# A change to a kernel

A Trainium2 kernel in Tile. Each change is traced through the code before it is run; then its result is given, and at the end why.

## The inputs

From the reference program:

~~~python
D_MODEL = 1024
BATCH = 1
SEQ = 512
DEPTH = 2
MLA_HEADS = 8
MLA_NOPE = 64
MLA_ROPE = 32
MLA_V = 64
Q_LORA = 384
KV_LORA = 256
MLA_WIDTH = MLA_HEADS * MLA_V
DIL_PAIRS = ((128, 1), (512, 4), (2048, 16))
DIL_GROUPS = 3
DIL_HEADS = 8
DIL_HD = 64
DIL_WIDTH = DIL_HEADS * DIL_HD
ROT_DIM = DIL_HD // 4
MIX_WIDTH = MLA_WIDTH + DIL_WIDTH
ROPE_THETA = 500000.0
Q_BLOCK = 128
EPS = 1e-6
IN_SPLITS = (Q_LORA, KV_LORA, MLA_ROPE, MLA_WIDTH, 3 * DIL_GROUPS * DIL_WIDTH, DIL_WIDTH)
IN_WIDTH = Q_LORA + KV_LORA + MLA_ROPE + MLA_WIDTH + 3 * DIL_GROUPS * DIL_WIDTH + DIL_WIDTH
GRID_W = 64
CTX_LEN = 256
N_Q_HEADS = 8
N_KV_HEADS = 2
HEAD_DIM = 64
Q_PER_KV = N_Q_HEADS // N_KV_HEADS
ATTN_WIDTH = N_Q_HEADS * HEAD_DIM
KV_WIDTH = N_KV_HEADS * HEAD_DIM
ROPE_THETA_2 = 10000.0
POOL_WINDOWS = (2, 4, 8, 16)
POOL_GROUP = 128
POOL_WIDTH = POOL_GROUP * len(POOL_WINDOWS)
SG_GROUPS = 4
SG_GROUP_WIDTH = 128
SG_CHUNK = 128
SG_WIDTH = SG_GROUPS * SG_GROUP_WIDTH
CONV_K = 3
def setup_inputs(seed=0):
    out = dict(first_inputs(seed))
    for name, value in second_inputs(seed + 1).items():
        if name != "x":
            out[name + "_2"] = value
    return out
def setup_inputs(seed=0):
    import zlib
    import numpy as np
    out = dict(_drawn_inputs(seed))
    spreads = {}
    factors = {'norm_g': 8.0,
     'q_norm_g': 8.0,
     'kv_norm_g': 8.0,
     'ctx_2': 5.451,
     'q_gain_2': 8.0,
     'k_gain_2': 8.0,
     'sg_gain_2': 4.651,
     'router_g_b_2': 20.897,
     'router_e_b_2': 22.484,
     'sg_b_2': 3.356}
    for name, (base, spread) in spreads.items():
        noise = np.random.default_rng([zlib.crc32(name.encode()), seed]).standard_normal(out[name].shape)
        drawn = base * np.exp(spread * noise) if base else spread * noise
        out[name] = __import__('jax').numpy.asarray(drawn.astype(out[name].dtype))
    for name, factor in factors.items():
        out[name] = (out[name] * factor).astype(out[name].dtype)
    return out
~~~

## The kernel

This version passes the check below. Parts that the changes do not touch are left out, as marked.

~~~python
from itertools import chain, islice, repeat, zip_longest
import ml_dtypes
import numpy as np
import concourse.bass as bass
import concourse.tile as tile
from concourse import mybir
F32 = mybir.dt.float32
F32R = mybir.dt.float32r
BF16 = mybir.dt.bfloat16
I32 = mybir.dt.int32
U32 = mybir.dt.uint32
AF = mybir.ActivationFunctionType
# ... lines 13 to 18 left out
P = 128
# ... lines 20 to 38 left out
def layout(inp):
# ... lines 40 to 46 left out
    for L in range(2):
        wk = _kp(w[L])
        wc.append(_cat([wk[:, :, 0:336], wk[:, :, 336:672]]))
        vs = []
        for half in range(2):
            for g in range(3):
                c0 = 1184 + ((g * 3 + 2) * 8 + 4 * half) * 64
                vs.append(wk[:, :, c0 : c0 + 256])
        wv.append(_cat(vs))
        qs = []
        for hp in range(4):
            for t, g in QK_ORDER:
                qs.append(wk[:, :, _dil_cols(g, t, hp)])
        wqk.append(_cat(qs))
        gs = []
        for c0 in (672, 5792):
            for hp in range(4):
                gs.append(wk[:, :, c0 + hp * P : c0 + (hp + 1) * P])
        wg.append(_cat(gs))
# ... lines 66 to 68 left out
        for half in range(2):
            cols = [h * 96 + 64 + half * 16 + j for h in range(8) for j in range(16)]
            ms.append(uq[:, :, cols])
        for half in range(2):
            cols = [h * 128 + 64 + d for h in range(4 * half, 4 * half + 4) for d in range(64)]
            ms.append(ukv[:, :, cols])
        for hp in range(4):
            cols = [h * 96 + d for h in (2 * hp, 2 * hp + 1) for d in range(64)]
            ms.append(uq[:, :, cols])
            cols = [h * 128 + d for h in (2 * hp, 2 * hp + 1) for d in range(64)]
            ms.append(ukv[:, :, cols])
        wm.append(_cat(ms))
        ok = _kp(f["w_out"][L])
        os_ = []
        for grp in range(4):
            for n in range(2):
                os_.append(ok[:, 2 * grp : 2 * grp + 2, n * 512 : (n + 1) * 512])
        wo.append(_cat(os_))
# ... lines 87 to 124 left out
    for key in ("even_w_out_2", "odd_w_out_2"):
        ok = _kp(f[key][0])
        mo.append(_cat([
# ... lines 128 to 137 left out
    for L in range(2):
        for e in range(16):
            gk, uk, dk = _kp(f["w_gate_2"][L, e]), _kp(f["w_up_2"][L, e]), _kp(f["w_down_2"][L, e])
            gu = np.concatenate([gk, uk], axis=2)
            me.append(_cat([gu, dk[:, :, 0:512], dk[:, :, 512:1024]]))
# ... lines 143 to 146 left out
def constants():
# ... lines 148 to 191 left out
    for w in (2, 4, 8, 16):
        ic.append(w / (np.clip(tt + w - w // 2, 0, S) - np.clip(tt - w // 2, 0, S)))
# ... lines 194 to 208 left out
class Phase:
# ... lines 210 to 219 left out
    def __exit__(self, *a):
# ... lines 221 to 223 left out
        for tags in self.groups:
            for tag in tags:
                k.of.pop(tag, None)
# ... lines 227 to 230 left out
class K:
    def __init__(self, tc, ins, sb, ps, dr):
        self.tc, self.nc, self.I, self.sb, self.ps, self.dr = tc, tc.nc, ins, sb, ps, dr
# ... lines 234 to 238 left out
        self.of = {}
# ... lines 240 to 246 left out
    def t(self, shape, tag, bufs, dt=F32):
        pool = self.sb if tag in ("wraw", "whi", "wlo", "cath", "catl") else self.two if tag == "big" else self.of.get(tag, self.pool)
        if TAGS is not None:
            n = int(np.prod(shape[1:])) * (2 if dt == BF16 else 4)
            key = (pool.name, tag)
            TAGS[key] = max(TAGS.get(key, 0), n * bufs)
        return pool.tile(shape, dt, tag=tag, bufs=bufs, name=self.nm(tag))
# ... lines 254 to 273 left out
    def bank(self, tag, dt=F32):
        bufs = {"mm": 3, "s": 2, "pt": 2, "av": 1}[tag]
        return self.ps.tile([P, 512], dt, tag=tag, bufs=bufs, name=self.nm("ps" + tag))
    def raw(self, src, off, n):
        raw = self.t([P, n], "wraw", 4)
        self.nc.sync.dma_start(raw, src[:, off : off + n])
        return raw
    def weights(self, src, off, n, gate=None, raw=None, sub=None, tag=None):
        nc = self.nc
        if raw is None:
            raw = self.raw(src, off, n)
        if gate is not None:
            m = gate.shape[-1]
            r3 = raw.rearrange("p (a b) -> p a b", b=m)
            nc.gpsimd.tensor_tensor(r3, r3, gate.unsqueeze(1).to_broadcast([P, n // m, m]), ALU.mult)
        hi = self.t([P, n], *(tag or ("whi", 3)), F32R)
        lo = self.t([P, n], *(tag or ("wlo", 3)), F32R)
        self.split_to(hi, lo, raw, sub)
        if self.extra is not None:
            for _ in range(self.rate):
                next(self.extra, None)
        return hi, lo
    def mm3(self, out, lhs, rhs, first, last):
        mm = self.nc.tensor.matmul
        mm(out, lhs[0], rhs[0], start=first, stop=False)
        mm(out, lhs[0], rhs[1], start=False, stop=False)
        mm(out, lhs[1], rhs[0], start=False, stop=last)
    def fm(self, w, nk, rhs):
        acc = self.bank("mm")
        for c in range(nk):
            wc = (w[0][:, c * P : (c + 1) * P], w[1][:, c * P : (c + 1) * P])
            self.mm3(acc, wc, rhs[c], c == 0, c == nk - 1)
        return acc
    def copy(self, out, in_):
        self.flip ^= 1
        if self.flip:
            self.nc.scalar.activation(out, in_, AF.Copy)
        else:
            self.nc.vector.tensor_copy(out, in_)
    def rsqrt(self, ss, n, eps=True):
        out = []
        run(self.rsqrt_steps(ss, n, out.append, eps))
# ... lines 316 to 339 left out
    def split_to(self, hi, lo, src, sub=None):
        self.nc.scalar.activation(hi, src, AF.Copy)
        (sub or self.nc.vector).tensor_tensor(lo, src, hi.bitcast(F32), ALU.subtract)
    def transpose_norm(self, xn, hT, i):
        run(self.norm_steps(xn, hT, i))
    def norm_steps(self, xn, hT, i):
        nc = self.nc
        for q in range(2):
            pt = self.bank("pt")
            for j in range(4):
                k = 4 * q + j
                nc.tensor.transpose(pt[:, j * P : (j + 1) * P], xn[:, k * P : (k + 1) * P], self.ident)
            src = pt.rearrange("p (k t) -> p k t", k=4)
            c0 = i * P
            ks = slice(4 * q, 4 * q + 4)
            self.split_to(hT[0][:, ks, c0 : c0 + P], hT[1][:, ks, c0 : c0 + P], src)
# ... lines 356 to 366 left out
def weave(units, fill):
    total, done, j = sum(c for c, _ in fill), 0.0, 0
    for u, unit in enumerate(units):
# ... lines 370 to 374 left out
def block1_layer(k, L, x, hT):
    nc, I, t, fm = k.nc, k.I, k.t, k.fm
# ... lines 377 to 384 left out
    def wc_weights(half):
        return [
            k.weights(I["wc"][L], half * 2688 + k0_ * 336, nk * 336, raw=raws[k0_ // 3] if half == 0 else None,
                      tag=("v4", 10) if half == 0 and k0_ < 6 else None, sub=nc.gpsimd if L and half == 0 else None)
            for k0_, nk in chunks
        ]
    def latents(half, i):
        acc = k.bank("mm")
        for c in range(8):
            w = wc[half][c // 3]
            o = (c % 3) * 336
            k.mm3(acc[:, 0:336], tok(c, slice(i * P, (i + 1) * P)),
                  (w[0][:, o : o + 336], w[1][:, o : o + 336]), c == 0, c == 7)
        dst = cts[i][:, half * 336 : (half + 1) * 336]
        if L and half == 0:
            nc.scalar.activation(dst, acc[:, 0:336], AF.Copy)
# ... lines 401 to 412 left out
    def normal(i, xn):
# ... lines 414 to 416 left out
        elif not L:
            wc.append(wc_weights(0))
    if L:
# ... lines 420 to 426 left out
        def turned(i):
            nc.scalar.activation(us[i], us[i], AF.Copy, scale=rss[i])
            return k.norm_steps(us[i], hT, i)
        with k.tc.manual_schedule(engines={ENG.PE, ENG.SP, ENG.Pool, ENG.Activation, ENG.DVE}):
# ... lines 431 to 448 left out
            wc.append(wc_weights(1))
# ... lines 450 to 457 left out
    def qk(hp):
        out = qks[hp] = {}
        tiles = []
        R = []
        def block(b):
            if b % 4 == 0:
                R.append(t([P, 512], "rope", 3))
            tt, g = QK_ORDER[b]
            acc = fm(k.weights(I["wqk"][L], (hp * 6 + b) * 1024, 1024), 8, hfm)
            if (tt, g) == (1, 0):
# ... lines 468 to 471 left out
                nc.scalar.activation(body, acc, AF.Copy)
            else:
                dst = body = t([P, 512], "qk", 10)
                nc.scalar.activation(
                    dst.rearrange("p (r l) -> p r l", r=4),
                    acc.rearrange("p (l r) -> p r l", r=4),
                    AF.Copy,
# ... lines 479 to 481 left out
            tiles.append(body)
# ... lines 483 to 485 left out
        def rope():
            dil_cs = t([P, 2, 512], "v4", 10)
            nc.sync.dma_start(dil_cs, I["dil_cs"])
            for j in range(2):
# ... lines 490 to 495 left out
                else:
                    for sl, perm in ((slice(0, 32), "p (r l) -> p r l"), (slice(32, 64), "p (r l) -> p l r")):
# ... lines 498 to 504 left out
    def vproj(half):
        vs = vss[half] = {}
        ws = {}
        def tile(g, i):
            if i == 0:
                base = (half * 3 + g) * 2048
                ws[g] = [k.weights(I["wv"][L], base + c * 1024, 1024) for c in range(2)]
                vs[g] = t([P, 4, 256], "v4", 10)
            acc = k.bank("mm")
            sl = slice(i, 512, 4) if g else slice(i * P, (i + 1) * P)
            for c in range(8):
                w, o = ws[g][c // 4], (c % 4) * 256
                k.mm3(acc[:, 0:256], tok(c, sl), (w[0][:, o : o + 256], w[1][:, o : o + 256]), c == 0, c == 7)
            if g:
                nc.scalar.activation(vs[g][:, i, :], acc[:, 0:256], AF.Copy, scale=0.5)
            else:
                for src, dst in ((0, 64), (64, 0)):
                    nc.scalar.activation(vs[g][dst : dst + 64, (i + (src > 0)) % 4, :], acc[src : src + 64, 0:256], AF.Copy, scale=0.5)
        return [(2.6, lambda g=g, i=i: tile(g, i)) for g in (1, 2, 0) for i in range(4)]
    def gate(which, hp):
        def step():
            acc = fm(k.weights(I["wg"][L], (which * 4 + hp) * 1024, 1024), 8, hfm)
# ... lines 527 to 530 left out
    def wout(grp, ws=None):
        ws = ws or []
        def halves(i):
            if not ws:
                ws.extend(k.weights(I["wo"][L], grp * 2048 + n * 1024, 1024) for n in range(2))
            cat = cats[grp]
            for n in range(2):
                acc = k.bank("mm")
                for b in range(2):
                    cs = slice(i * P, (i + 1) * P)
                    w = ws[n]
                    k.mm3(acc, (cat[0][:, b, cs], cat[1][:, b, cs]),
# ... lines 543 to 547 left out
    def proj(hp):
        w = []
        def query():
            w.append(k.weights(I["wm"][L], 1792 + hp * 640, 640, tag=None if hp else ("k0", 2)))
            qa = fm(w[0], 3, cT[0:3])
            for e in range(2):
                h = 2 * hp + e
                q = t([96, 512], "qk", 10)
                nc.scalar.activation(q[0:64, :], qa[e * 64 : e * 64 + 64, :], AF.Copy, scale=-MLA_SCALE)
# ... lines 557 to 559 left out
        def key():
            ka = fm((w[0][0][:, 384:640], w[0][1][:, 384:640]), 2, cT[3:5])
            for e in range(2):
# ... lines 563 to 565 left out
                mq[2 * hp + e].append(kt)
# ... lines 567 to 573 left out
    if len(wc) < 2:
        wc.append(wc_weights(1))
# ... lines 576 to 591 left out
    def latent(b):
        pt = k.bank("pt")
        for i in range(4):
            nc.tensor.transpose(pt[:, i * P : (i + 1) * P], cts[i][:, b * P : (b + 1) * P], ident)
        c_ = t([P, 2, 512], "v4", 10, F32R)
        nc.scalar.activation(c_[:, 0, :], pt, AF.Copy, scale=gs[:, b : b + 1])
        nc.vector.scalar_tensor_tensor(c_[:, 1, :], pt, gs[:, b : b + 1], c_[:, 0, :].bitcast(F32), op0=ALU.mult, op1=ALU.subtract)
        cT.append((c_[:, 0, :], c_[:, 1, :]))
# ... lines 600 to 616 left out
    pt = k.bank("pt")
    for i in range(4):
        nc.tensor.transpose(pt[0:32, i * P : (i + 1) * P], ko[:, i, :], ident)
    krT = t([32, 512], "krT", 1)
    k.copy(krT, pt[0:32, :])
    w1 = k.weights(I["wm"][L], 0, 768)
    w2 = k.weights(I["wm"][L], 768, 1024)
    qx = []
    for b in range(2):
        qx.append(fm((w1[0][:, b * 384 : (b + 1) * 384], w1[1][:, b * 384 : (b + 1) * 384]), 3, cT[0:3]))
# ... lines 627 to 637 left out
    for half in range(2):
        v = t([P, 4, 256], "v4", 10)
        for i in range(4):
            acc = k.bank("mm")
            for c in range(2):
                o = half * 512 + c * 256
                ct = cT[3 + c]
                k.mm3(acc[:, 0:256], (ct[0][:, i * P : (i + 1) * P], ct[1][:, i * P : (i + 1) * P]),
                      (w2[0][:, o : o + 256], w2[1][:, o : o + 256]), c == 0, c == 1)
            nc.scalar.activation(v[:, i, :], acc[:, 0:256], AF.Copy, scale=0.5)
        vm.append(v)
# ... lines 649 to 657 left out
    def scores(u):
# ... lines 659 to 662 left out
        rows = slice(e * 64, e * 64 + 64)
# ... lines 664 to 667 left out
        cs = slice(i * P, (i + 1) * P)
        if not dil:
            q, kt = mq[hh]
            nc.tensor.matmul(sp, q[:, cs], kt, start=True, stop=True)
# ... lines 672 to 674 left out
        else:
# ... lines 676 to 685 left out
            nc.tensor.matmul(sp[:, 256:384], q1[rows, cs], k1[rows, cs], start=True, stop=True)
            nc.tensor.matmul(sp[:, 384:512], q2[rows, cs], k2[rows, cs], start=True, stop=True)
# ... lines 688 to 691 left out
    def transposed(u):
        h, i = u // 4, u % 4
        hd = heads[h]
        pt = k.bank("pt")
        for j in range(4):
            nc.tensor.transpose(pt[:, j * P : (j + 1) * P], hd.pr[i][:, j * P : (j + 1) * P], ident)
# ... lines 698 to 701 left out
        k.copy(dst, pt.rearrange("p (j q) -> p j q", j=4))
    def values(h):
        dil, hh = h // 8, h % 8
        e, hp = hh % 2, hh // 2
        rows = slice(e * 64, e * 64 + 64)
# ... lines 707 to 732 left out
        if e == 1:
# ... lines 734 to 743 left out
            k.split_to(cat[0][:, hp % 2, :], cat[1][:, hp % 2, :], sg)
# ... lines 745 to 766 left out
    for w, fill in enumerate(fills):
# ... lines 768 to 770 left out
    if L:
        k.kvw = [k.weights(I["ew"], c * 1024, 1024) for c in range(2)]
    w3 = wout(3, [k.weights(I["wo"][L], 6144 + n * 1024, 1024, tag=("v4", 10) if n else None) for n in range(2)])
# ... lines 774 to 781 left out
def adaln(k, rows):
    nc, I, t = k.nc, k.I, k.t
# ... lines 784 to 792 left out
    for L in range(2):
# ... lines 794 to 802 left out
        for j in (*range(16, 48), *range(16)):
            if L == 0 and j == 0:
                sC = cond("c_ctx")
            w = t([P, D], "wraw", 4)
# ... lines 807 to 842 left out
def wout2(k, src, grp, cat, x, g1B):
    ws = [k.weights(src, (grp * 2 + n) * 1024, 1024, gate=g1B[:, n * 512 : (n + 1) * 512]) for n in range(2)]
    def tiles():
        for i in range(4):
            for n in range(2):
                acc = k.bank("mm")
                for b in range(2):
                    cs = slice(i * P, (i + 1) * P)
                    w = ws[n]
                    k.mm3(acc, (cat[0][:, b, cs], cat[1][:, b, cs]),
# ... lines 853 to 857 left out
def token_acc(k, ws, lhs, nk, acc=None, c0=None):
    acc = k.bank("mm") if acc is None else acc
    for c in range(nk) if c0 is None else range(c0, c0 + 4):
        w = ws[c // 4]
        o = (c % 4) * 256
        k.mm3(acc[:, 0:256], lhs(c), (w[0][:, o : o + 256], w[1][:, o : o + 256]), c == 0, c == nk - 1)
    return acc
def tokmajor(k, ws, lhs, nk, dst):
    k.copy(dst, token_acc(k, ws, lhs, nk)[:, 0:256])
def hparts(hT):
    fmv = [(hT[0][:, c, :], hT[1][:, c, :]) for c in range(8)]
    def tok(i):
        sl = slice(i * P, (i + 1) * P)
        return lambda c: (hT[0][:, c, sl], hT[1][:, c, sl])
    return fmv, tok
def ctx_steps(k):
    nc, I, t = k.nc, k.I, k.t
# ... lines 875 to 887 left out
    def project(i):
# ... lines 889 to 892 left out
        acc = token_acc(k, k.kvw, lambda c: (aT[i][0][:, c, :], aT[i][1][:, c, :]), 8)
        nc.scalar.activation(T[:, i, :], acc[:, 0:256], AF.Copy)
# ... lines 895 to 901 left out
    def scale():
        T, rs = Tc["t"], []
        yield from k.rsqrt_steps(Tc["ss"], 4, rs.append)
# ... lines 905 to 908 left out
    def keys():
        T = Tc["t"]
        pt = k.bank("pt")
        for i in range(2):
            nc.tensor.transpose(pt[:, i * P : (i + 1) * P], T[:, i, 0:128], k.ident)
        KcT = t([P, D], "v4", 10)[:, 0:256]
        nc.scalar.activation(KcT, pt[:, 0:256], AF.Copy)
# ... lines 916 to 918 left out
def twice(k, dst, src):
    for half in (slice(0, 64), slice(64, 128)):
        k.nc.scalar.activation(dst[0][half, :], src, AF.Copy)
        k.nc.vector.tensor_tensor(dst[1][half, :], src, dst[0][half, :].bitcast(F32), ALU.subtract)
def even_mixer(k, x, rows):
    nc, I, t = k.nc, k.I, k.t
# ... lines 925 to 949 left out
    def final(i):
        nc.scalar.activation(x[:, i, :], x[:, i, :], AF.Copy, scale=rss[i][:, 0:1])
# ... lines 952 to 968 left out
    def finish(h0, nh):
        hs = slice(h0 * 64, (h0 + nh) * 64)
        for i in range(4):
            sq = t([P, 768], "pr", 3)[:, 0 : nh * 64]
            nc.scalar.activation(sq, T[i][:, hs], AF.Square, scale=0.125)
            v.tensor_reduce(ss[:, h0 * 4 + i * nh : h0 * 4 + (i + 1) * nh], sq.rearrange("p (h d) -> p h d", d=64), AX.X, ALU.add)
            a3 = T[i][:, hs].rearrange("p (h d) -> p h d", d=64)
            nc.gpsimd.tensor_tensor(a3, a3, gB[:, h0 : h0 + nh, :], ALU.mult)
            a5 = T[i][:, hs].rearrange("p (h a b d) -> p h a b d", h=nh, a=2, b=2)
# ... lines 978 to 988 left out
        for i in range(4):
            a3 = T[i][:, hs].rearrange("p (h d) -> p h d", d=64)
            v.tensor_tensor(a3, a3, rs[:, i * nh : (i + 1) * nh].unsqueeze(2).to_broadcast([P, nh, 64]), ALU.mult)
    def normal(i):
        acc = k.bank("mm")
# ... lines 994 to 996 left out
        nc.scalar.activation(T[i][:, 0:128], acc[:, 0:128], AF.Copy)
        nc.scalar.activation(V[:, i, :], acc[:, 128:256], AF.Copy)
    project, scale, keys = k.ctx
    turned = lambda i: k.norm_steps(us[i], hT, i)
    with k.tc.manual_schedule(engines={ENG.PE, ENG.SP, ENG.Pool, ENG.Activation, ENG.DVE}):
# ... lines 1002 to 1025 left out
        ahead = [k.weights(I["ew"], 2048, 1024)]
# ... lines 1027 to 1031 left out
    def query_weights(n):
        ws = ahead + [k.weights(I["ew"], (2 + 2 * n + c) * 1024, 1024) for c in range(len(ahead), 2)]
        ahead.clear()
        return ws
    def query(n, ws):
        for i in range(4):
            tokmajor(k, ws, tok(i), 8, T[i][:, 128 + n * 256 : 128 + (n + 1) * 256])
    pooled, cats = {}, {}
    def pool_weights(b):
        return k.weights(I["ew"], (6 + b) * 1024, 1024)
    def pool_means(b, w=None):
        acc = k.fm(w or pool_weights(b), 8, hfm)
# ... lines 1044 to 1046 left out
        nc.scalar.activation(p[:, 64:576], acc, AF.Copy)
        w = 2 << b
        wp = t([P, 512], *k.v4)
        nc.scalar.activation(wp, acc, AF.Copy, scale=float(w))
# ... lines 1051 to 1062 left out
    def pool_mix(b):
# ... lines 1064 to 1069 left out
        nc.scalar.activation(hi, y, AF.Copy, scale=psc[:, b : b + 1])
        v.scalar_tensor_tensor(lo, y, psc[:, b : b + 1], hi.bitcast(F32), op0=ALU.mult, op1=ALU.subtract)
    def wout(grp):
        tiles = []
        def half(i):
            if i == 0:
                tiles.append(wout2(k, I["mo"][0], grp, cats[grp], x, g1B))
# ... lines 1077 to 1079 left out
    def queries(hp):
        ptq = k.bank("pt")
        for i in range(4):
            nc.tensor.transpose(ptq[:, i * P : (i + 1) * P], T[i][:, (hp + 1) * P : (hp + 2) * P], ident)
        for e in range(2):
            rows_ = slice(e * 64, e * 64 + 64)
            Q = Qs[(hp, e)] = t([P, 512], "Q", 4, F32R)
            nc.scalar.activation(Q[0:64, :], ptq[rows_, :], AF.Copy, scale=-0.125)
            v.scalar_tensor_tensor(Q[64:128, :], ptq[rows_, :], -0.125, Q[0:64, :].bitcast(F32), op0=ALU.mult, op1=ALU.subtract)
    def scores(u):
        hp, i, e = u // 8, u % 8 // 2, u % 2
        g, cs = hp // 2, slice(i * P, (i + 1) * P)
        sx, sc = k.bank("s"), k.bank("mm")
        for part in range(2):
            nc.tensor.matmul(sx, Qs[(hp, e)][:, cs], Kx[g][part], start=part == 0, stop=part == 1)
        for part in range(2):
            nc.tensor.matmul(sc[:, 0:256], Qs[(hp, e)][:, cs], Kc[g][part], start=part == 0, stop=part == 1)
# ... lines 1097 to 1107 left out
    def transposed(u):
        PT = PTs[u] = t([P, 6, P], "PT", 4)
        for nk, o in ((4, 0), (2, 4)):
            pt = k.bank("pt")
            for j in range(nk):
                nc.tensor.transpose(pt[:, j * P : (j + 1) * P], prs[u][:, (o + j) * P : (o + j + 1) * P], ident)
            k.copy(PT[:, o : o + nk, :], pt[:, 0 : nk * P].rearrange("p (j q) -> p j q", j=nk))
    def values(u):
        hp, i = u // 8, u % 8 // 2
        g, cs = hp // 2, slice(i * P, (i + 1) * P)
        if i == 0:
            k.av = k.bank("av")
        for kt in range(6):
            vv = V[:, kt, g * 64 : g * 64 + 64] if kt < 4 else ckv[:, kt * P - 256 + g * 64 : kt * P - 192 + g * 64]
            for e in range(2):
                nc.tensor.matmul(k.av[e * 64 : e * 64 + 64, cs], vv, PTs[u - 1 + e][:, kt, :], start=kt == 0, stop=kt == 5)
        if i == 3:
# ... lines 1125 to 1127 left out
            k.split_to(cat[0][:, hp % 2, :], cat[1][:, hp % 2, :], k.av)
# ... lines 1129 to 1136 left out
    ws = query_weights(1)
    finish(0, 6)
    query(1, ws)
# ... lines 1140 to 1146 left out
    ptx = k.bank("pt")
# ... lines 1148 to 1164 left out
    for w, fill in enumerate(fills):
# ... lines 1166 to 1168 left out
def odd_mixer(k, x, rows):
    nc, I, t = k.nc, k.I, k.t
# ... lines 1171 to 1184 left out
    for n in range(2):
        ws = k.ahead[2 * n : 2 * n + 2]
        if n:
            ws.append(k.weights(I["ow"], 3072, 1024))
        for i in range(4):
            tokmajor(k, ws, tok(i), 8, v[:, i, n * 256 : (n + 1) * 256])
# ... lines 1191 to 1200 left out
    def block(kind, b):
        return k.fm(k.weights(I["ow"], (4 + kind * 4 + b) * 1024, 1024), 8, hfm)
    def conv(b, cat):
        hx = t([P, 512], "qk", 8)
        nc.scalar.activation(hx, block(0, b), AF.Copy)
# ... lines 1206 to 1214 left out
        k.split_to(cat[0][:, b % 2, :], cat[1][:, b % 2, :], zc)
    def spatial(g, cat):
# ... lines 1217 to 1223 left out
        k.split_to(cat[0][:, g % 2, :], cat[1][:, g % 2, :], y)
# ... lines 1225 to 1247 left out
SMALL = ("iota", "tri", "info", "rw", "lg", "sm", "cmp", "rank", "G", "lgr", "gm", "ge", "gsum", "e2", "w1", "w2", "sec", "We", "Ws",
         "Ab", "pos", "pos16", "most", "over", "oh", "row", "spread", "ix", "ws", "vinf", "vpos", "ivx", "ivw",
         "rs_v2", "rs_y2", "rs_h2", "rs_u2")
def moe(k, L, x, rows, out):
    nc, I, t, tc = k.nc, k.I, k.t, k.tc
# ... lines 1253 to 1274 left out
    def turned(i):
        src = ys[i]
        tT = tTs[i] = xgs[i].rearrange("p (c t) -> p c t", c=8)
        for q in range(2):
            pt = k.bank("pt")
            for j in range(4):
                nc.tensor.transpose(pt[:, j * P : (j + 1) * P], src[:, (4 * q + j) * P : (4 * q + j + 1) * P], ident)
            nc.scalar.activation(tT[:, 4 * q : 4 * q + 4, :], pt.rearrange("p (k t) -> p k t", k=4), AF.Copy)
    def logits(i):
# ... lines 1284 to 1286 left out
        nc.scalar.activation(lgr[:, i, :], o, AF.Copy)
# ... lines 1288 to 1290 left out
    def scaled(i, engine):
        engine.tensor_tensor(ys[i], x[:, i, :], A, ALU.mult)
# ... lines 1293 to 1297 left out
    def modulate(i, engine, cs=slice(0, D)):
        if engine is v:
            v.scalar_tensor_tensor(ys[i][:, cs], ys[i][:, cs], rss[i], sh[:, cs], op0=ALU.mult, op1=ALU.add)
        else:
            nc.scalar.activation(ys[i][:, cs], ys[i][:, cs], AF.Copy, scale=rss[i])
            engine.tensor_tensor(ys[i][:, cs], ys[i][:, cs], sh[:, cs], ALU.add)
        if cs.stop == D:
# ... lines 1305 to 1320 left out
        r = rank[:, i, :].rearrange("p (g e) -> p g e", e=4)
        v.tensor_reduce(r, gt, AX.X, ALU.add)
        yield
        v.tensor_scalar(G[:, i, :], rank[:, i, 0:4], 0.0, None, op0=ALU.is_equal)
        yield
        Gb = G[:, i, :].unsqueeze(2).to_broadcast([P, 4, 4])
        v.scalar_tensor_tensor(Ab[:, i, :].rearrange("p (g e) -> p g e", e=4), r[:, 1:5, :], 2.0, Gb, op0=ALU.is_lt, op1=ALU.mult)
        yield
    def before(i):
        o = rt[:, i * 16 : i * 16 + 16]
        for j in range(i):
            nc.tensor.matmul(o, tri[:, P : 2 * P], Ab[:, j, :], start=j == 0, stop=False)
        nc.tensor.matmul(o, tri[:, 0:P], Ab[:, i, :], start=i == 0, stop=True)
    def spots():
        o = rt[:, 0:64].rearrange("p (i e) -> p i e", e=16)
        v.tensor_scalar(pos, Ab, -8192.0, 8192.0, op0=ALU.mult, op1=ALU.add)
        v.tensor_tensor(pos16, pos, o, ALU.add)
        v.tensor_tensor(pos, pos, o, ALU.add)
    def second(i):
        r = rank[:, i, :].rearrange("p (g e) -> p g e", e=4)
        Gb = G[:, i, :].unsqueeze(2).to_broadcast([P, 4, 4])
        v.scalar_tensor_tensor(sec[:, i, :].rearrange("p (g e) -> p g e", e=4), r[:, 1:5, :], 1.0, Gb, op0=ALU.is_equal, op1=ALU.mult)
    def places(dst, e_pos, e_info, c0=0, c1=5):
        oh = t([P, 4, P], "oh", 2, BF16)
        o = dst[:, c0:c1]
        if c0 == 0:
            nc.tensor.matmul(o, tri[:, P : 2 * P], tri[:, 2 * P + 16 : 2 * P + 16 + c1], start=True, stop=False)
        v.tensor_tensor(oh, iota.unsqueeze(1).to_broadcast([P, 4, P]), e_pos.to_broadcast([P, 4, P]), ALU.is_equal)
        for i in range(4):
            nc.tensor.matmul(o, oh[:, i, :], e_info[:, i, c0:c1], start=c0 > 0 and i == 0, stop=i == 3)
    def indices(src, n, nm):
        gi = t([P, n], nm, 5, U32)
        with nc.allow_low_precision(reason="sums of small whole numbers"):
            v.tensor_reduce(gi, src[:, :, 0:2], AX.X, ALU.add)
        return gi
    def slot_weights(src, n, nm):
        ws = t([P, n], nm, 5)
        v.tensor_reduce(ws, src[:, :, 2:5], AX.X, ALU.add)
        return ws
    idx, wts = [], []
    def place(e0, n, c0=0, c1=5):
        pix = rt[:, 64:144].rearrange("p (e c) -> p e c", c=5)
        for e in range(e0, e0 + n):
            places(pix[:, e, :], pos16[:, :, e : e + 1], info[:, :, e, :], c0, c1)
        if c0 == 0:
            gi = indices(pix[:, e0 : e0 + n, :], n, "ix")
            idx.extend(gi[:, j : j + 1] for j in range(n))
        if c1 == 5:
            ws = slot_weights(pix[:, e0 : e0 + n, :], n, "ws")
            wts.extend(ws[:, j : j + 1] for j in range(n))
    def fetch(gi, xg):
        nc.gpsimd.indirect_dma_start(
            out=xg, out_offset=None, in_=tscr, in_offset=bass.IndirectOffsetOnAxis(ap=gi, axis=0),
            bounds_check=S - 1, oob_is_err=False,
        )
        return xg
    wsrc = lambda e: I["me"][L * 16 + e]
    def gate_up(e):
        raw = t([P, 4096], "big" if e % 4 < 2 else "bigm", 2)
        for c2 in range(2):
            hs = slice(c2 * 2048, (c2 + 1) * 2048)
            nc.sync.dma_start(raw[:, hs], wsrc(e)[:, hs])
        return [raw[:, c * 1024 : (c + 1) * 1024] for c in range(4)]
    def transposed(pts):
        xT = (t([P, 8, P], "xTh", 2, F32R), t([P, 8, P], "xTl", 2, F32R))
        for q, pt in enumerate(pts):
            ks = slice(4 * q, 4 * q + 4)
            k.split_to(xT[0][:, ks, :], xT[1][:, ks, :], pt.rearrange("p (k t) -> p k t", k=4))
        return xT
    def turn(xg):
        def banks():
            for q in range(2):
                pt = k.bank("pt")
                for j in range(4):
                    nc.tensor.transpose(pt[:, j * P : (j + 1) * P], xg[:, (4 * q + j) * P : (4 * q + j + 1) * P], ident)
                yield pt
        return transposed(banks())
    raws = [gate_up(e) for e in range(4)]
    raw0 = raws[0]
    pre = []
# ... lines 1401 to 1413 stand in the diff
        logits(0)
        modulate(0, nc.gpsimd)
        k.arrive(1)
        square(2)
        scaled(2, v)
        turned(1)
        k.arrive(1)
        turned(2)
        logits(1)
        modulate(1, nc.gpsimd)
        both(rms(2, 1), route(0))
        modulate(2, v)
        k.arrive(1)
        scaled(3, v)
        square(3)
        logits(2)
        turned(3)
        both(rms(3, 1), route(1))
        modulate(3, v)
        if out is None:
            k.next = brow(k, rows[1], 1, ("cath", 1)), brow(k, rows[1], 0, ("catl", 1))
        logits(3)
        split0(1, nc.gpsimd)
        for i in range(2):
            before(i)
        both(route(2), route(3))
        before(2)
        before(3)
        spots()
        place(0, 1, 0, 2)
        fetch(idx[0], xgs[0])
        split0(2, nc.gpsimd)
        for j in range(4):
            second(j)
        place(1, 3, 0, 2)
        fetch(idx[1], xgs[1])
    def store(y, gi):
        nc.gpsimd.indirect_dma_start(
            out=xbuf, out_offset=bass.IndirectOffsetOnAxis(ap=gi, axis=0), in_=y, in_offset=None,
            bounds_check=S - 1, oob_is_err=False, compute_op=ALU.add,
        )
    def hidden(gu):
        th = t([P, 256], "pr", 2)
        nc.scalar.activation(th, gu[:, 0:256], AF.Tanh, scale=0.5)
        v.scalar_tensor_tensor(th, th, 1.0, gu[:, 0:256], op0=ALU.add, op1=ALU.mult)
        v.tensor_tensor(th, gu[:, 256:512], th, ALU.mult)
        return th
    def up(e):
        xT = turn(fetch(idx[e], xgs[e % 4]) if e > 1 else xgs[e])
        gu = k.bank("s")
        raw = raws[e] if e < len(raws) else gate_up(e)
        for c1 in range(4):
            w = pre[c1] if e == 0 and c1 < 3 else k.weights(None, 0, 1024, raw=raw[c1])
            for cc in range(2):
                c = c1 * 2 + cc
                k.mm3(gu, (xT[0][:, c, :], xT[1][:, c, :]),
# ... lines 1470 to 1489 stand in the diff
            store(y, idx[e])
        return y
    gm, ge, gs = small([P, 4], "gm"), small([P, 4, 4], "ge"), small([P, 4], "gsum")
    e2, w1, w2, Ws = small([P, 4], "e2"), small([P, 4], "w1"), small([P, 4], "w2"), small([P, 4, 16], "Ws")
    def weigh():
        L5 = lg.rearrange("p i (g e) -> p i g e", e=4)
        Gb = G.unsqueeze(3).to_broadcast([P, 4, 4, 4])
        v.tensor_reduce(gm, lg[:, :, 0:4], AX.X, ALU.max)
        v.tensor_tensor(ge, lg[:, :, 0:4], gm.unsqueeze(2).to_broadcast([P, 4, 4]), ALU.subtract)
        nc.scalar.activation(ge, ge, AF.Exp)
        v.tensor_reduce(gs, ge, AX.X, ALU.add)
        v.scalar_tensor_tensor(We, sec, 2.0, Ab, op0=ALU.mult, op1=ALU.subtract)
        Wv = We.rearrange("p i (g e) -> p i g e", e=4)
        v.tensor_tensor(Wv, Wv, L5[:, :, 1:5, :], ALU.mult)
        v.tensor_reduce(e2, We, AX.X, ALU.add)
        nc.scalar.activation(e2, e2, AF.Exp)
        v.scalar_tensor_tensor(gs, e2, 1.0, gs, op0=ALU.add, op1=ALU.mult)
        v.reciprocal(gs, gs)
        v.tensor_scalar(w1, gs, 0.5, None, op0=ALU.mult)
        v.tensor_tensor(w2, w1, e2, ALU.mult)
        v.tensor_tensor(w2, w2, w1, ALU.subtract)
        wide = lambda w: w.unsqueeze(2).to_broadcast([P, 4, 16])
        v.tensor_tensor(We, Ab, wide(w1), ALU.mult)
        v.tensor_tensor(Ws, sec, wide(w2), ALU.mult)
        v.tensor_tensor(We, We, Ws, ALU.add)
        for c in range(2, 4):
            v.tensor_copy(info[:, :, :, c], We)
            v.tensor_tensor(We, We, info[:, :, :, c], ALU.subtract)
        v.tensor_copy(info[:, :, :, 4], We)
    total = k.bank("mm")
    for j in range(4):
        nc.tensor.matmul(total[:, 0:16], tri[:, P : 2 * P], Ab[:, j, :], start=j == 0, stop=j == 3)
    most = small([P, 1], "most")
    v.tensor_reduce(most, total[:, 0:16], AX.X, ALU.max)
    over = small([P, 1], "over", I32)
    v.tensor_scalar(over, most, -float(P), 0.0, op0=ALU.add, op1=ALU.max)
    reg = nc.values_load(over[0:1, 0:1], min_val=0, max_val=S)
    with tc.If(reg > 0):
        spare = t([P, D], "y", 4)
        nc.gpsimd.memset(spare, 0.0)
        weigh()
        with tc.For_i(0, 16, 1) as ev:
            inf = t([P, 4, 5], "vinf", 1, BF16)
            v.tensor_copy(inf, info[:, :, bass.ds(ev, 1), :].rearrange("p i o c -> p i (o c)"))
            for part in range(1, 4):
                ps_ = t([P, 4, 1], "vpos", 1, BF16)
                v.tensor_scalar(ps_, pos[:, :, bass.ds(ev, 1)], -float(P * part), None, op0=ALU.add)
                px = k.bank("mm")
                places(px[:, 0:5], ps_, inf)
                p5 = px[:, 0:5].rearrange("p (e c) -> p e c", c=5)
                gi, wv = indices(p5, 1, "ivx"), slot_weights(p5, 1, "ivw")
                xg = fetch(gi, spare)
                xT = t([P, D], "wraw", 4).rearrange("p (c t) -> p c t", c=8)
                for q in range(2):
                    pt = k.bank("pt")
                    for j in range(4):
                        nc.tensor.transpose(pt[:, j * P : (j + 1) * P], xg[:, (4 * q + j) * P : (4 * q + j + 1) * P], ident)
                    k.copy(xT[:, 4 * q : 4 * q + 4, :], pt.rearrange("p (k t) -> p k t", k=4))
                gu = k.bank("s")
                for c2 in range(4):
                    raw = t([P, 1024], "wraw", 4)
                    nc.sync.dma_start(raw, I["me"][bass.ds(ev + L * 16, 1), :, c2 * 1024 : (c2 + 1) * 1024].rearrange("o p n -> p (o n)"))
                    for cc in range(2):
                        c = c2 * 2 + cc
                        nc.tensor.matmul(gu, xT[:, c, :], raw[:, cc * 512 : (cc + 1) * 512], start=c == 0, stop=c == 7)
                hm = hidden(gu)
# ... lines 1556 to 1562 stand in the diff
                    raw = t([P, 1024], "wraw", 4)
                    o0 = 4096 + n * 1024
                    nc.sync.dma_start(raw, I["me"][bass.ds(ev + L * 16, 1), :, o0 : o0 + 1024].rearrange("o p n -> p (o n)"))
                    acc = k.bank("mm")
                    for c in range(2):
                        nc.tensor.matmul(acc, hs[:, c * P : (c + 1) * P], raw[:, c * 512 : (c + 1) * 512], start=c == 0, stop=c == 1)
                    ns = slice(n * 512, (n + 1) * 512)
# ... lines 1570 to 1575 stand in the diff
            v.tensor_copy(row, idx[15])
            spread = t([P, 4, P], "spread", 1, F32R)
            for i in range(4):
# ... lines 1579 to 1584 stand in the diff
            down(e, hm)
# ... lines 1586 to 1593 stand in the diff
    k.hT = hT = [t([P, 8, 512], "big", 2, F32R) for _ in range(2)]
    A1, sh1 = k.next
    rss.clear()
    us = [t([P, D], "xg", 4) for _ in range(4)]
    def added(i):
        for n in range(2):
            ns = slice(n * 512, (n + 1) * 512)
            acc = k.bank("mm")
            nc.tensor.matmul(acc, spread[:, i, :], yh[:, ns], start=True, stop=False)
            nc.tensor.matmul(acc, spread[:, i, :], yl[:, ns], start=False, stop=True)
            v.tensor_tensor(x[:, i, ns], acc, x[:, i, ns], ALU.add)
            yield
        nc.scalar.activation(t([P, D], "y", 4), x[:, i, :], AF.Square, scale=float(D ** -0.5), accum_out=ss[:, i : i + 1])
        (nc.gpsimd if i else v).tensor_tensor(us[i], x[:, i, :], A1, ALU.mult)
    def normed(i):
        v.scalar_tensor_tensor(us[i], us[i], rss[i], sh1, op0=ALU.mult, op1=ALU.add)
    with tc.manual_schedule(engines={ENG.PE, ENG.Pool, ENG.Activation, ENG.DVE, ENG.SP}):
        k.ahead = [k.weights(I["ow"], c * 1024, 1024) for c in range(2)]
        y = down(15, hm)
        for i in range(4):
            nc.sync.dma_start(x[:, i, :], xbuf[i * P : (i + 1) * P, :])
        yh, yl = t([P, D], "y", 4, F32R), t([P, D], "y", 4, F32R)
        for n in range(2):
            ns = slice(n * 512, (n + 1) * 512)
            k.split_to(yh[:, ns], yl[:, ns], y[:, ns])
        run(added(0))
        run(added(1))
        both(rms(0, 1), added(2))
        normed(0)
        both(rms(1, 1), added(3))
        k.transpose_norm(us[0], hT, 0)
        normed(1)
        both(rms(2, 1), rms(3, 1))
        k.transpose_norm(us[1], hT, 1)
        normed(2)
        k.transpose_norm(us[2], hT, 2)
        normed(3)
        k.ahead.append(k.weights(I["ow"], 2048, 1024))
        k.transpose_norm(us[3], hT, 3)
def body(tc, I, out, stop=None):
    nc = tc.nc
    with (
        tc.tile_pool(name="sb", bufs=1) as sb,
        tc.tile_pool(name="ps", bufs=1, space=PSUM) as ps,
        tc.tile_pool(name="dr", bufs=1, space=DRAM) as dr,
    ):
        k = K(tc, I, sb, ps, dr)
        x = sb.tile([P, 4, D], F32, name="x")
        def dump():
            for i in range(4):
                nc.sync.dma_start(out[i * P : (i + 1) * P, :], x[:, i, :])
        k.ctx_kv = dr.tile([P, 512], F32, name="ctx_kv")
        k.xbuf = dr.tile([S, D], F32, name="xbuf")
        rows = {}
        def tables():
            k.dil_mask = k.pool.tile([P, 4, 512], BF16, name="dil_mask")
            nc.sync.dma_start(k.dil_mask, I["dil_mask"])
            k.mla_cs_tm = k.pool.tile([P, 2, 4, 16], F32, name="mla_cs_tm")
            nc.sync.dma_start(k.mla_cs_tm, I["mla_cs_tm"])
        with k.phase("two"):
            k.two = k.pool
            with tc.manual_schedule(engines={mybir.EngineType.PE, mybir.EngineType.SP}):
                first = Phase(k, "one", (), True)
                late = Phase(k, "late", (LATE,), False, "right")
                first.__enter__()
                late.__enter__()
                hT = [k.t([P, 8, 512], "big", 2, F32R) for _ in range(2)]
                k.rows = rows
                k.extra = adaln(k, rows)
                k.late = tables
                k.gB = k.t([P, D], "v4", 10)
                for i in range(4):
                    nc.sync.dma_start(x[:, i, :], I["x"][i * P : (i + 1) * P, :])
                    if i == 0:
                        k.ident = k.const("ident", [P, P])
                        nc.sync.dma_start(k.gB, I["norm_g"][0:1, :].to_broadcast([P, D]))
                opened = []
                def turn():
                    if not opened:
                        first.close()
                        opened.append(Phase(k, "early", (EARLY,), False).__enter__())
                        k.v4 = ("e4", 7)
                    else:
                        late.close()
                        opened.append(Phase(k, "even", (), True, "right").__enter__())
                k.turn = turn
                for L in range(2):
                    block1_layer(k, L, x, hT)
                    k.late = None
                k.extra = None
                even_mixer(k, x, rows)
                for ph in reversed(opened):
                    ph.close()
            if stop == "h0m":
                return dump()
            with k.phase("moe0", SMALL, ("v4",), ("xg",), ("y",), ("bigm",)):
                moe(k, 0, x, rows, None)
            if stop == "h1":
                return dump()
            with k.phase("odd", ("PT", "gc", "rope", "pr", "qk", "k0"), ("v4",)):
                odd_mixer(k, x, rows)
            if stop == "h1m":
# ... lines 1696 to 1712 left out
~~~

## The check

Each version is built for the chip and then run in the instruction-level simulator with its race detector on. The run must end, and the outputs must be finite and agree with the reference within bounds. A version can fail by a data race, a semaphore race, a deadlock, NaN or inf, wrong values, a read of memory that it has not written, or a refusal by the build. The simulator fills memory that was never written with NaN and refuses most reads of bytes that still belong to an earlier tile. Tile gives a tile its slot at its first write; tiles of one tag take their slots in the order in which the code first writes them, while other ready work may be reordered; a deadlock over slots is found when the kernel is built. The race detector takes semaphore waits and drains, with what follows from them, as order. Queue order serves between TensorE's matmuls and transposes, except in the row-tile case below; on another engine it does not order a compute instruction's write after an earlier compute instruction's read, whatever the distance. It also counts as data races, when nothing orders them, two engines on one PSUM bank and 32-partition quadrant, reads included; two matmuls from different row tiles of one tiling mode into one bank and quadrant; and two Pool instructions in which different Q7 cores both read or both write the same 16 partitions, the cores being counted from each operand's start partition. A wait on an engine's compute instruction covers its earlier compute instructions. Most reads of SBUF or PSUM bytes last written under another tensor's name are refused, padding included.

## Change 1, to the kernel above

~~~diff
--- before.py
+++ after.py
@@ -1401,13 +1401,13 @@
     def split0(c, engine):
         pre.append(k.weights(None, 0, 1024, raw=raw0[c], sub=engine))
     with tc.manual_schedule(engines={ENG.PE, ENG.Pool, ENG.Activation, ENG.DVE}):
-        split0(0, nc.gpsimd)
         k.arrive()
         square(0)
-        scaled(0, nc.gpsimd)
+        scaled(0, v)
         k.arrive()
         square(1)
-        scaled(1, v)
+        scaled(1, nc.gpsimd)
+        split0(0, nc.gpsimd)
         run(rms(0, 2))
         turned(0)
         k.arrive(1)
@@ -1470,20 +1470,23 @@
                       (w[0][:, cc * 512 : (cc + 1) * 512], w[1][:, cc * 512 : (cc + 1) * 512]), c == 0, c == 7)
         hm = hidden(gu)
         return hm
+    downs = []
+    def down_weights(e):
+        for n in range(2):
+            downs.append(k.weights(wsrc(e), 4096 + n * 1024, 1024, sub=nc.gpsimd, tag=None))
     def down(e, hm):
         pt = k.bank("pt")
         for j in range(2):
             nc.tensor.transpose(pt[:, j * P : (j + 1) * P], hm[:, j * P : (j + 1) * P], ident)
-        hs = t([P, 256], "hs", 2)
-        nc.scalar.activation(hs, pt[:, 0:256], AF.Copy)
+        hs = t([P, 256], "hs", 1, F32R), t([P, 256], "hsl", 1, F32R)
+        k.split_to(*hs, pt[:, 0:256])
         y = t([P, D], "y", 4)
-        ws = t([P, 1024], "wraw", 4), t([P, 1024], "wraw", 4)
-        for n, w in enumerate(ws):
-            nc.sync.dma_start(w, wsrc(e)[:, 4096 + n * 1024 : 4096 + (n + 1) * 1024])
-        for n, w in enumerate(ws):
+        for n in range(2):
+            w = downs.pop(0)
             acc = k.bank("mm")
             for c in range(2):
-                nc.tensor.matmul(acc, hs[:, c * P : (c + 1) * P], w[:, c * 512 : (c + 1) * 512], start=c == 0, stop=c == 1)
+                cs = slice(c * 512, (c + 1) * 512)
+                k.mm3(acc, (hs[0][:, c * P : (c + 1) * P], hs[1][:, c * P : (c + 1) * P]), (w[0][:, cs], w[1][:, cs]), c == 0, c == 1)
             ns = slice(n * 512, (n + 1) * 512)
             v.scalar_tensor_tensor(y[:, ns], acc, wts[e], g2B[:, ns], op0=ALU.mult, op1=ALU.mult)
         if e < 15 or out is not None:
@@ -1556,7 +1559,7 @@
                 pt = k.bank("pt")
                 for j in range(2):
                     nc.tensor.transpose(pt[:, j * P : (j + 1) * P], hm[:, j * P : (j + 1) * P], ident)
-                hs = t([P, 256], "hs", 2)
+                hs = t([P, 256], "hs", 1)
                 k.copy(hs, pt[:, 0:256])
                 y = t([P, D], "y", 4)
                 for n in range(2):
@@ -1570,6 +1573,7 @@
                     v.scalar_tensor_tensor(y[:, ns], acc, wv, g2B[:, ns], op0=ALU.mult, op1=ALU.mult)
                 store(y, gi)
     hm = up(0)
+    down_weights(0)
     for e in range(15):
         if e == 3 and out is None:
             row = small([P, 1], "row")
@@ -1579,6 +1583,8 @@
                 v.tensor_scalar(spread[:, i, :], iota, row, -float(P * i), op0=ALU.subtract, op1=ALU.is_equal)
         if e < 14:
             nxt = up(e + 1)
+            if e:
+                down_weights(e)
             if e == 0:
                 weigh()
                 place(0, 4, 2, 5)
@@ -1586,8 +1592,10 @@
             if e < 3:
                 place(4 * e + 4, 4)
             hm = nxt
+    down_weights(14)
     down(14, hm)
     hm = up(15)
+    down_weights(15)
     if out is not None:
         down(15, hm)
         return
~~~

### Trace

1. Hunks in order.
 - (a) The manual block in `moe`: `split0(0, nc.gpsimd)` moves behind `scaled(1, ...)`, `scaled(0)` goes to DVE and `scaled(1)` to Pool. Touches `pre`, `whi`/`wlo`, `ys[0]`, `ys[1]`.
 - (b) `downs` and `down_weights(e)`: two `k.weights` per expert with `tag=None`, so `wraw` 4, `whi` 3, `wlo` 3.
 - (c) `down`: `hs` becomes the pair `hs`/`hsl`, 1 slot each, F32R, filled by `split_to`. The two `wraw` tiles go, and plain matmuls become `mm3` on `downs.pop(0)`.
 - (d) Overflow path: `hs` bufs 2 to 1.
 - (e) Calls: `down_weights(0)` before the loop, `down_weights(e)` after `up(e + 1)` for e from 1 to 13, then 14 and 15.

2. Hunk (a). Is the order of `pre` disturbed? `pre.append` still runs for c = 0, then `split0(1, ...)` after `logits(3)`, then `split0(2, ...)`. `up(0)` reads `pre[c1]` for c1 < 3, so pre[0], pre[1], pre[2] keep their chunks. Three `whi` slots hold these three, and none is asked for a fourth time inside the block. The `scaled` calls are plain products `ys[i] = x[:, i, :] * A`, legal on either engine because every operand is in SBUF; Tile makes the semaphores from the new writer to later readers such as `turned(0)`. The bodies of `square` and `arrive` are left out.

3. Hunk (c), operands. `k.split_to(*hs, pt[:, 0:256])` does `nc.scalar.activation(hi, src, AF.Copy)`, then a DVE `tensor_tensor(lo, src, hi.bitcast(F32), ALU.subtract)`. The DVE instruction has one PSUM input (`pt`) and one SBUF input, within the one-PSUM-input rule on the Trainium skill's PSUM page. Do ACT and DVE meet on the bank of `pt`? The subtract reads `hi`, which the ACT copy writes, so that dependency orders them.

4. Matmul shapes. Per n the lhs is `hs[0][:, c*128:(c+1)*128]`, K = 128 and M = 128; rhs is `w[0][:, c*512:(c+1)*512]`, N = 512, one full 2 KiB bank. c = 0 starts the group and c = 1 ends it: six matmuls. All parts are F32R. The chunk at 4096 + n*1024 of `me` holds `dk[:, :, n*512:...]` flattened as two 512-wide K chunks, so columns and K index agree with the old slices.

5. Which values are popped? Run by hand: `down_weights(0)` pushes two, `down(0)` pops two. At e = 1, `up(2)`, push two for expert 1, `down(1)` pops them. At e = 7 the same. At e = 13, `up(14)`, push, pop. e = 14 skips the body because of `if e < 14`. Then `down_weights(14)`, `down(14, hm)`, `up(15)`, `down_weights(15)`. The list is FIFO and never empty at a pop, so values belong to the right expert.

6. `whi` slots in the loop. Can `down_weights(0)` jam `up(1)`? The two tiles of expert 0 stay live until the matmuls of `down(0)`, leaving one slot for four tiles of `up(1)`. If a tile of `up(1)` needs a slot held by expert 0, it waits for `down(0)`. `down(0)` needs `hm` of `up(0)`, `wts[0]` from `weigh` and `place`, a `pt` bank and an `mm` bank. The `pt` banks requested before it are those of `turn` in `up(1)`, whose copies need no `whi`. This region is outside any `manual_schedule`, so other ready work can come forward. No cycle is visible there.

7. Hunk (d). One `hs` slot in a loop body: written by `k.copy`, read by the matmuls of the same pass, then free. It is the same byte size as the F32R `hs`, 1024 bytes per partition. The second former slot is matched by `hsl`, so the growth is nil.

8. The tail, with `out is None`, which `moe(k, 0, x, rows, None)` takes. The early `down(15, hm)` and `return` are skipped. At that point `down_weights(15)` has run, so two `whi` and two `wlo` tiles are filled and remain live: their last readers are the `mm3` calls of `down(15, hm)`. The next lines are
`with tc.manual_schedule(engines={ENG.PE, ENG.Pool, ENG.Activation, ENG.DVE, ENG.SP}):`
`k.ahead = [k.weights(I["ow"], c * 1024, 1024) for c in range(2)]`
`y = down(15, hm)`.
Both `ahead` tiles also use the default `("whi", 3)` and `("wlo", 3)`.

9. Count the slots. Expert 15 n = 0: one. Expert 15 n = 1: two. `ahead[0]`: the third, once the last tile of `up(15)` has been read. `ahead[1]`: a fourth tile against `bufs` 3. Could `ahead[0]` free its slot? It is read by `tokmajor` in `odd_mixer` through `ws = k.ahead[2 * n : 2 * n + 2]`, far later. So `ahead[1]` can only take a slot of expert 15.

10. Who releases that slot? The matmuls of `down(15)`. They need `hs`, whose first write is `nc.scalar.activation(hi, src, AF.Copy)` inside `k.split_to(*hs, ...)`. In this block Activation is manually scheduled, so its instructions are taken in written order: hi of `ahead[0]`, hi of `ahead[1]`, then `hs`. The hi of `ahead[1]` waits for the matmuls of `down(15)`; these wait for `hs`; `hs` stands behind hi of `ahead[1]`.

11. Does anything break the cycle? Does `self.t` send these tags to another pool? `t` gives `whi` and `wlo` to `self.sb` whatever the phase, and the count 3 comes from `weights`. Before the change `down(15)` took its weights from `wraw` as raw F32 and held no `whi`, so `ahead[0]`, `ahead[1]` and the later third one filled exactly three slots. No free slot appears now. The `wlo` writes have the same shortage on DVE: the lo of `ahead[1]` precedes the lo part of `hs`.

12. Remaining: `raw` of `ahead` uses `wraw`, whose four slots are released by the splits, so it adds no first cause. The reference bounds do not come into play, because scheduling fails earlier.

13. Weighing. Hunks (a), (c) and (d) trace clean, and the loop has a way forward. The tail needs four live `whi` tiles in three slots, with the freeing work queued behind the blocked write on Activation. This does not depend on timing, and slot cycles are found when the kernel is built. The forecast is a deadlock in the manual block at the end of the first `moe`. The remaining doubt is how strictly that block keeps Activation in written order.

Verdict before the run: it deadlocks (chance of passing: 4 in 100).

### Result

The version deadlocked.

~~~text
DeadlockException: Deadlock detected!
Tile whi_2978_14082 (needed by I-14084, InstActivation from kernel.py::341) is waiting for a slot of tag 'whi' of pool 'sb' (bufs=3); all of that tag's slots are held by whi_2963_14056, whi_2966_14062, whi_2975_14076.
Tile wraw_3061_14598 (needed by I-14599, InstDMACopy from kernel.py::279) is waiting for a slot of tag 'wraw' of pool 'sb' (bufs=4); all of that tag's slots are held by wraw_2977_14080, wraw_3022_14262, wraw_3037_14413, wraw_3056_14563.
If the tiles on a line above must be live at the same time, raise bufs= for their tag or give some of them another tag.
  line 1717, in kernel: with tile.TileContext(nc) as tc:
~~~

## Trying a fix

Steps 8 to 10 found it: whi_2963 and whi_2966 are expert 15's, whi_2975 is `ahead[0]`, and whi_2978 is `ahead[1]`, the fourth against bufs=3. A repair must issue `down(15, hm)` before the `k.ahead` splits; that keeps the split weights and adds no memory.

~~~diff
--- before.py
+++ after.py
@@ -1617,6 +1617,6 @@
         v.scalar_tensor_tensor(us[i], us[i], rss[i], sh1, op0=ALU.mult, op1=ALU.add)
     with tc.manual_schedule(engines={ENG.PE, ENG.Pool, ENG.Activation, ENG.DVE, ENG.SP}):
+        y = down(15, hm)
         k.ahead = [k.weights(I["ow"], c * 1024, 1024) for c in range(2)]
-        y = down(15, hm)
         for i in range(4):
             nc.sync.dma_start(x[:, i, :], xbuf[i * P : (i + 1) * P, :])
~~~

On Activation and DVE the `hs` and `hsl` writes now precede the `ahead` splits, so the matmuls of `down(15)` can release both `whi` and both `wlo` slots. `ahead[0]` takes the third slot and `ahead[1]` a freed one; the later third `ahead` tile makes exactly three. Space is unchanged. The remaining risk is a second fault in code the build had not reached, such as the second `moe`, or a race that the deadlock hid; both look small. Chance of passing: 88 in 100.

The patched version passed the check.

The patched version passed, which confirms that the deadlock is gone, and the check found no second fault behind it; it was not run on a chip. The patch cures the fault for the check and keeps every hunk of the change. It gives up the early issue of the two `ahead` splits in front of `down(15, hm)`. The word "must" in the try is too strong: a fourth slot for `whi` and `wlo` would also end this wait, at the price of SBUF, but it was not run.

## Why change 1 failed

The deciding rule is the message's own: a tile waits while "all of that tag's slots are held". When, for every slot of the tag, the instruction that would free it, or one that it depends on, is written behind the waiting one on a manually scheduled engine, the wait cannot end. Here the matmuls of `down(15, hm)` free the slot, and the `hs` copy that they need stands behind the waiting copy on Activation.

In the original kernel the same order was safe, because `down` took raw `wraw` tiles and held no `whi`. The `wraw` line of the message is likely a consequence: the raw of `ahead[1]` is kept because its split cannot run, and later loads fill the other slots.

On a chip. The build stops while the instructions are being ordered, so no program exists and nothing reaches a chip.

The trace in hindsight. The forecast of a deadlock was right, and steps 8 to 10 decided it. The message settles the open doubt of step 13 about how strictly the block keeps Activation in order, and it agrees with step 12, since the `wraw` line likely follows from the blocked split. Step 11 also named a `wlo` shortage on DVE. The message does not list it, so the run does not confirm it; in the patched version the moved `down(15, hm)` puts the lo of `hs` first and removes it as well. Step 2 left the bodies of `square` and `arrive` open, and nothing in the result turned on them.

To carry over. When weights move from a raw tag to a shared split tag and stay live into a manually scheduled block, count that tag's live tiles at each later allocation, and check that neither the instruction which frees a slot nor anything that it depends on, on whatever engine, stands behind the one waiting for the slot.
